# A change to a kernel

A Trainium2 kernel in raw Bass. Each change is traced through the code before it is run; then its result is given, and at the end why.

## The inputs

From the reference program:

~~~python
D_MODEL = 1024
BATCH = 1
SEQ = 1024
DEPTH = 1
N_META = 16
GRID_W = 64
BRANCH_W = D_MODEL // 2
D_MIX = 3 * BRANCH_W
NORM_EPS = 1e-6
NA_HD = 64
NA_HEADS = BRANCH_W // NA_HD
WIN_R = 8
WIN_C = 16
GLA_HEADS = 4
GLA_DV = BRANCH_W // GLA_HEADS
GLA_DK = GLA_DV // 2
GLA_KW = GLA_HEADS * GLA_DK
GLA_LR = 16
GLA_NORMALIZER = 16.0
GLA_CHUNK = 64
GLA_NORM_EPS = 1e-5
RW_N = 64
RW_HEADS = BRANCH_W // RW_N
RW_W_LORA = 64
RW_A_LORA = 64
RW_V_LORA = 32
RW_GN_EPS = 64e-5
CONV_W = 3
NA_COLS = 4 * BRANCH_W
GLA_COLS = 2 * GLA_KW + 2 * BRANCH_W + 2 * GLA_LR
RW_SHIFT_COLS = 3 * BRANCH_W + 2 * RW_W_LORA + 2 * RW_A_LORA
RW_COLS = RW_SHIFT_COLS + BRANCH_W
P_IN = NA_COLS + GLA_COLS + RW_COLS
_first_inputs = first_inputs
_narrow_inputs = first_inputs
DEPTH_2 = 2
N_MIXERS = 2
HEAD_DIM = 64
N_Q_HEADS = D_MODEL // HEAD_DIM
N_KV_HEADS = N_Q_HEADS // 4
GQA_GROUP = N_Q_HEADS // N_KV_HEADS
WINDOW = 128
BLOCK = 128
ROT_DIM = HEAD_DIM // 4
ROPE_THETA = 500000.0
def setup_inputs(seed=0):
    out = dict(first_inputs(seed))
    for name, value in second_inputs(seed + 1).items():
        if name != "x":
            out[name + "_2"] = value
    return out
def setup_inputs(seed=0):
    import zlib
    import numpy as np
    out = dict(_drawn_inputs(seed))
    spreads = {}
    factors = {'attn_sink_2': 64.0, 'lru_b_rgate_2': 55.421, 'lru_b_igate_2': 33.595}
    for name, (base, spread) in spreads.items():
        noise = np.random.default_rng([zlib.crc32(name.encode()), seed]).standard_normal(out[name].shape)
        drawn = base * np.exp(spread * noise) if base else spread * noise
        out[name] = __import__('jax').numpy.asarray(drawn.astype(out[name].dtype))
    for name, factor in factors.items():
        out[name] = (out[name] * factor).astype(out[name].dtype)
    return out
~~~

## The kernel

This version passes the check below. Parts that the changes do not touch are left out, as marked.

~~~python
from contextlib import ExitStack, contextmanager
import numpy as np
import concourse.bass as bass
from concourse import mybir
F32 = mybir.dt.float32
I32 = mybir.dt.int32
U32 = mybir.dt.uint32
ALU = mybir.AluOpType
ACT = mybir.ActivationFunctionType
AX = mybir.AxisListType
P = 128
D = 1024
KD = D // P
SEQ = 1024
META = 16
# ... lines 16 to 18 left out
COLS = X0 + SEQ
NT = SEQ // P
# ... lines 21 to 24 left out
BW = 512
# ... lines 26 to 36 left out
NE, FF, CAP = 16, 1024, 128
HALF_FF = FF // 2
SLABS = 24
# ... lines 40 to 42 left out
        self.sem, self.n = sem, 0
    def up(self, by=1):
        self.n += by
        return self.sem, by
    def now(self):
        return self.sem, self.n
# ... lines 49 to 62 left out
    def sb(self, name, shape, dt=F32):
        return self.own(name, shape, dt)
    def sem(self, name):
        t = Tally(self.ctx.enter_context(self.nc.semaphore(f"{name}_{self.number}")))
        self.tallies.append(t)
        return t
# ... lines 69 to 71 left out
        for first in [n for n in numbers if n - 1 not in numbers]:
# ... lines 73 to 82 left out
        st = Stage(k, sb, ctx)
# ... lines 84 to 86 left out
    gp, done = k.nc.gpsimd, k.constants_done
# ... lines 88 to 95 left out
        gp.affine_select(out=ap, in_=ap, compare_op=ALU.is_ge, fill=0.0, base=base, pattern=[[col, cols]],
                         channel_multiplier=part).then_inc(*done.up())
# ... lines 98 to 110 left out
    k.first = [sb(f"first_block{i}", [P, KD, P], F32) for i in range(2)]
# ... lines 112 to 117 left out
        xt, dump, stat = ([st.sb(f"{n}{u}", [P, w]) for u in range(4)]
                          for n, w in (("x_tile", D), ("squares", D), ("norm_stats", 2)))
# ... lines 120 to 123 left out
        scaled, turned, stored = st.sem("scaled"), st.sem("turned"), st.sem("hnT_stored")
        n = NT + 1
        rows = [P] * NT + [META]
# ... lines 127 to 190 left out
def project(pe, ps, w, src, spans, banks, out_rows=P):
# ... lines 192 to 223 left out
        qT = [st.sb(f"na_q{x}", [P, SEQ]) for x in range(2)]
# ... lines 225 to 232 left out
        s_sb = [st.sb(f"na_scores{u}", [P, 3 * P]) for u in range(6)]
        pT = [st.sb(f"na_probs_T{u}", [P, 3, P]) for u in range(6)]
        stat = [st.sb(f"na_stats{u}", [P, 4, 2]) for u in range(3)]
# ... lines 236 to 241 left out
        projected, copied, sig, gated = st.sem("projected"), st.sem("copied"), st.sem("gate_sigmoid"), st.sem("gated")
# ... lines 243 to 274 left out
        def bank(i):
            return ps[2 * (i // 2 % 3) + i % 2]
# ... lines 277 to 391 left out
        def turn_tensor(pe, p, i):
            pe.wait_ge(*taken(at[V, p][1] + 2))
            if i < 2:
                pe.wait_ge(*taken(at[K, p][1] + i - 1))
            else:
                pe.wait_ge(vcopied.sem, 5 * p + i - 1)
            for j in range(4 * i, 4 * i + 4):
                x = pe.transpose(turn_bank(p, i)[:, (j % 4) * P:(j % 4 + 1) * P], vT[:, j // 5, 4 * (j % 5):4 * (j % 5) + 4, :].rearrange("p a b -> p (a b)"),
                                 c["ident"][:, :])
            x.then_inc(*vturned.up())
# ... lines 402 to 633 left out
    back = slice(COLS - 1, X0 - 1, -1)
# ... lines 635 to 650 left out
        gd, up = st.sb("gla_gd", [48, COLS]), st.sb("gla_up", [48, 2 * P])
# ... lines 652 to 658 left out
        S = [st.sb(f"gla_state{d}", [P, NC + 2, P]) for d in range(2)]
# ... lines 660 to 663 left out
        made, emptied = st.sem("made"), [st.sem(f"emptied{b}") for b in range(3)]
        lowered, logged, logsig, summed = (st.sem(n) for n in ("lowered", "logged", "log_sigmoid", "summed"))
        grown, ended = st.sem("grown"), st.sem("ended")
        scored, masked, turned, turn_copied, outer, decayed, chain = (st.sem(n) for n in (
            "scored", "masked", "turned", "turn_copied", "outer", "decayed", "chain"))
# ... lines 669 to 681 left out
        def bank(*name):
            return ps[number[name] % 3]
# ... lines 684 to 1144 left out
        S, eps = st.sb("rw_state", [P, 2, CH]), st.sb("rw_eps", [P, 1])
# ... lines 1146 to 1152 left out
        projected, copied, mixed_in, ranked, lora, tanhed = (st.sem(n) for n in (
            "projected", "raw_copied", "convolved", "low_rank", "lora", "tanhed"))
# ... lines 1155 to 2162 left out
def load_out_project(sp, src, blocks, w, wt, xt, src_in, w_in, taken, beside=lambda t: None):
    wv = w.rearrange("(b p) n -> p b n", p=P)
    def rows(t):
# ... lines 2166 to 2189 left out
def block_one_out(k, ps, io, mix, X, sb):
    nc = k.nc
    with stage(k, sb) as st:
        BLOCKS, HALF_K, PAIRS = 12, 6, 4
        wt, first = st.sb("out_w", [P, BLOCKS, D]), st.sb("out_first", [P, BLOCKS, 4 * P])
        third = st.sb("out_third", [P, BLOCKS, 2 * P])
        w_sum, x_sum = st.sb("out_w_sums", [P, 3, HALF_K, 512]), st.sb("out_in_sums", [P, 4, HALF_K, P])
        kept, u4 = [st.sb(f"out_kept{i}", [P, 512]) for i in range(2)], st.sb("out_u4", [P, 512])
        dump, g, eps = wt[:, 0, :], st.sb("final_g", [P, D]), st.sb("rms_eps", [P, 1])
        h_rows = [st.sb(f"h_in{i}", [P, D]) for i in range(4)]
        stat = [st.sb(f"out_stats{i}", [P, 4]) for i in range(NT)]
# ... lines 2201 to 2206 left out
        made, joined, w_summed, x_summed, copied = (st.sem(n) for n in (
# ... lines 2208 to 2210 left out
        REST = ("s4b22", "s1t1", "s2t2", "s3t3", "22t4")
        PRODUCTS = [(0, "11"), (1, "11"), (0, "12b21"), (1, "12b21")] + [(p, n) for p in range(2) for n in REST] + [
            (p, n) for p in range(2, PAIRS) for n in ("11", "12b21", *REST)]
        LATER = ("x12", "u2", "u4", "12", "u3", "22", "x22", "x21", "21")
        JOINS = [(0, "x11"), (0, "11"), (1, "x11"), (1, "11")] + [(p, n) for p in range(2) for n in LATER] + [
            (p, n) for p in range(2, PAIRS) for n in ("x11", "11", *LATER)]
        W_SUMS = [f"{t}_{j}" for t in ("t1", "t2", "t3", "t4") for j in range(HALF_K)]
        X_SUMS = ("s1", "s2", "s4", "s3")
# ... lines 2219 to 2222 left out
        FREED = {(0, "22t4"): (0, "11"), (1, "s4b22"): (1, "11"), (1, "s1t1"): (0, "x12"),
# ... lines 2224 to 2228 left out
        def made_at(p, name):
            return PRODUCTS.index((p, name)) + 1
        def joined_at(p, name):
            return JOINS.index((p, name)) + 1
        def w_summed_at(name):
            return W_SUMS.index(name) + 1
        def x_summed_at(p, name):
            return len(X_SUMS) * p + X_SUMS.index(name) + 1
        bank = lambda p, name: ps[BANK[p][name]]
# ... lines 2238 to 2241 left out
        block = lambda p, r, down: rows_of(p)[:, HALF_K * down:HALF_K * down + HALF_K, row_cols(p, r)]
# ... lines 2243 to 2261 left out
        def tensor(pe):
            def raw(p, b):
# ... lines 2264 to 2292 left out
                pe.wait_ge(x_summed.sem, x_summed_at(p, "s4"))
# ... lines 2294 to 2302 left out
                pe.wait_ge(x_summed.sem, x_summed_at(p, "s3"))
# ... lines 2304 to 2306 left out
        def sum_inputs(en, p):
            a11, a12, a21, a22 = (block(p, r, down) for r in range(2) for down in range(2))
            if p < 2:
                for b in range(BLOCKS):
                    en.wait_ge(mix_in[b].sem, 16)
            else:
                en.wait_ge((third_in if p == 2 else fourth_in).sem, 16)
            if p:
                en.wait_ge(made.sem, made_at(p - 1, "s1t1"))
            en.tensor_tensor(x_sum[:, 0], a21, a22, ALU.add).then_inc(*x_summed.up())
            en.wait_ge(x_summed.sem, x_summed_at(p, "s1"))
            if p:
                en.wait_ge(made.sem, made_at(p - 1, "s2t2"))
            en.tensor_tensor(x_sum[:, 1], x_sum[:, 0], a11, ALU.subtract).then_inc(*x_summed.up())
            en.wait_ge(x_summed.sem, x_summed_at(p, "s2"))
            en.tensor_tensor(x_sum[:, 3], a12, x_sum[:, 1], ALU.subtract).then_inc(*x_summed.up())
            if p:
                en.wait_ge(made.sem, made_at(p - 1, "s3t3"))
            en.tensor_tensor(x_sum[:, 2], a11, a21, ALU.subtract).then_inc(*x_summed.up())
        def vector(ve):
            def sum_weights():
                for j in range(HALF_K):
                    if j:
                        for h in range(2):
                            ve.wait_ge(w_in[j][h].sem, 16)
                    else:
                        ve.wait_ge(*ahead[0])
                        ve.wait_ge(*ahead[1])
                    ve.tensor_tensor(weight(j, right), weight(j, right), weight(j, left), ALU.subtract).then_inc(*w_summed.up())
                for j in range(HALF_K):
                    ve.wait_ge(w_in[HALF_K + j][1].sem, 16)
                    ve.wait_ge(w_summed.sem, w_summed_at(f"t1_{j}"))
                    ve.tensor_tensor(w_sum[:, 0, j, :], weight(HALF_K + j, right), weight(j, right),
                                     ALU.subtract).then_inc(*w_summed.up())
                for j in range(HALF_K):
                    ve.wait_ge(w_summed.sem, w_summed_at(f"t2_{j}"))
                    ve.tensor_tensor(w_sum[:, 1, j, :], w_sum[:, 0, j, :], weight(j, left), ALU.subtract).then_inc(*w_summed.up())
                for j in range(HALF_K):
                    ve.wait_ge(w_in[HALF_K + j][0].sem, 16)
                    ve.tensor_tensor(w_sum[:, 2, j, :], w_sum[:, 0, j, :], weight(HALF_K + j, left),
                                     ALU.subtract).then_inc(*w_summed.up())
            def join(out, a, b, op=ALU.add):
                ve.tensor_tensor(out, a, b, op).then_inc(*joined.up())
            def first_joins(p):
                h = h_rows[2 * p % 4][:, left]
                ve.wait_ge(h_in[2 * p % 4].sem, 16 * (p // 2 + 1))
                ve.wait_ge(copied.sem, p + 1)
                join(h, kept[p % 2][:, :], h)
                ve.wait_ge(made.sem, made_at(p, "12b21"))
                ve.wait_ge(joined.sem, joined_at(p, "x11"))
# ... lines 2357 to 2366 left out
            def later_joins(p):
                u, upper, lower = kept[p % 2], h_rows[2 * p % 4], h_rows[(2 * p + 1) % 4]
                ve.wait_ge(made.sem, made_at(p, "s4b22"))
                join(upper[:, right], bank(p, "s4b22")[:, :], upper[:, right])
                ve.wait_ge(copied.sem, p + 1)
                ve.wait_ge(made.sem, made_at(p, "s2t2"))
                join(u[:, :], bank(p, "s2t2")[:, :], u[:, :])
                ve.wait_ge(joined.sem, joined_at(p, "u2"))
                join(u4[:, :], bank(p, "s1t1")[:, :], u[:, :])
                ve.wait_ge(joined.sem, joined_at(p, "u4"))
# ... lines 2377 to 2379 left out
                ve.wait_ge(made.sem, made_at(p, "s3t3"))
                join(u[:, :], bank(p, "s3t3")[:, :], u[:, :])
                join(u4[:, :], bank(p, "s3t3")[:, :], u4[:, :])
                ve.wait_ge(joined.sem, joined_at(p, "22"))
# ... lines 2384 to 2387 left out
                ve.wait_ge(made.sem, made_at(p, "22t4"))
                ve.wait_ge(joined.sem, joined_at(p, "x21"))
# ... lines 2390 to 2399 left out
        def scalar(ac):
            def keep(p):
                ac.wait_ge(made.sem, made_at(p, "11"))
                if p >= 2:
                    ac.wait_ge(joined.sem, joined_at(p - 2, "x21"))
                ac.activation(kept[p % 2][:, :], bank(p, "11")[:, :], ACT.Copy).then_inc(*copied.up())
            def squares(t, ready):
                s = stat[t]
                for h, name in ready:
                    ac.wait_ge(joined.sem, joined_at(t // 2, name))
                    cols = slice(512 * h, 512 * h + 512)
                    ac.activation(dump[:, cols], h_rows[t % 4][:, cols], ACT.Square, accum_out=s[:, h:h + 1]).then_inc(*squared.up())
# ... lines 2412 to 2418 left out
            for rows, h in ((range(1, HALF_K), 0), (range(HALF_K, BLOCKS), 0), (range(HALF_K, BLOCKS), 1), (range(1, HALF_K), 1)):
                for b in rows:
                    cols = slice(512 * h, 512 * h + 512)
                    ac.dma_start(wt[:, b, cols], wv[:, b, cols]).then_inc(*w_in[b][h].up(16))
# ... lines 2423 to 2432 left out
        def gpsimd(gp):
            gp.memset(eps[:, :], 1e-6).then_inc(*eps_set.up())
            for p in range(1, PAIRS):
                sum_inputs(gp, p)
# ... lines 2437 to 2441 left out
def mixer_out(k, ps, io, mix, blocks, w, layer, X, sb):
    pass
def transpose_x(nc, c, ps, X, xT, st, x_in=None):
    turned, even, odd = st.sem("x_turned"), st.sem("x_even_copied"), st.sem("x_odd_copied")
    def part(i):
        return xT[:, 4 * (i % 2):4 * (i % 2) + 4, (i // 2) * P:(i // 2 + 1) * P], \
            ps[i % 8][:, :].rearrange("p (b t) -> p b t", b=4)
    def tensor(pe):
        for i in range(2 * NT):
            t, h = i // 2, i % 2
            if x_in and h == 0:
                pe.wait_ge(*x_in[t].now())
            if i >= 8:
                pe.wait_ge((odd if h else even).sem, i // 2 - 3)
            for b in range(4):
                m = pe.transpose(ps[i % 8][:, b * P:b * P + P], X[:, t, (4 * h + b) * P:(4 * h + b + 1) * P],
                                 c["ident"][:, :])
            m.then_inc(*turned.up())
        pe.wait_ge(even.sem, NT)
        pe.wait_ge(odd.sem, NT)
    def scalar(ac):
        for i in range(0, 2 * NT, 2):
            ac.wait_ge(turned.sem, i + 1)
            ac.activation(*part(i), ACT.Copy).then_inc(*even.up())
    def vector(ve):
        for i in range(1, 2 * NT, 2):
            ve.wait_ge(turned.sem, i + 1)
            ve.tensor_copy(*part(i)).then_inc(*odd.up())
    tensor(nc.tensor)
    scalar(nc.scalar)
    vector(nc.vector)
def windowed_attention(k, c, ps, io, X, mix, sb):
    nc = k.nc
    with stage(k, sb) as st:
        HQ, HD, PAIRS = 16, 64, 8
        xT = st.sb("xT", [P, KD, SEQ])
        weights = st.sb("a_weights", [P, KD, D])
        flat = weights[:, :, :].rearrange("p k c -> p (k c)")
        wk = flat[:, 0:2048].rearrange("p (k c) -> p k c", k=KD)
        wv = flat[:, 2048:4096].rearrange("p (k c) -> p k c", k=KD)
        wq = [flat[:, 4096 + 2048 * i:6144 + 2048 * i].rearrange("p (k j c) -> p k j c", k=KD, j=2) for i in range(2)]
        rot, mask, sink = st.sb("rotate", [P, P]), st.sb("a_mask", [P, 3 * P]), st.sb("a_sink", [P, HQ])
        cos, sin = (st.sb(n, [P, SEQ]) for n in ("cos", "sin"))
        raw, tmp = (x[:, :, :].rearrange("p k c -> p (k c)") for x in k.first)
# ... lines 2486 to 2493 stand in the diff
        q_in, o_in, ln_in = [st.sem(f"a_wq_in{i}") for i in range(2)], st.sem("a_wo_in"), st.sem("ln_in")
        vmade, vtaken, projected, raw_copied, turned, cosined, sined, rotated = (st.sem(n) for n in (
            "v_made", "v_taken", "projected", "raw_copied", "rot_turned", "cosined", "sined", "rotated"))
        sunk, scored, chain, maxed, exped, inverted, spread = (st.sem(n) for n in (
            "sink_set", "scored", "chain", "maxed", "exped", "inverted", "spread"))
        p_turned, p_copied, pv, o_taken = (st.sem(n) for n in ("p_turned", "p_copied", "pv", "o_taken"))
# ... lines 2500 to 2505 stand in the diff
        blocks_of = lambda qb: range(max(qb - 1, 0), min(qb + 2, NT))
        width = lambda qb: P * len(blocks_of(qb))
        def out_step(i):
            t, j = (i - LAG) // 8, (i - LAG) % 8
            return (t, j // 4, 2 * (j % 4)) if 0 <= t < NT else None
        def norm_step(i, after):
# ... lines 2512 to 2518 stand in the diff
        def setup_gpsimd(gp):
            gp.memset(lst[:, 7:8], LN_EPS).then_inc(*g.up())
            gp.wait_ge(*g.now())
            gp.memset(mask[:, :], 0.0).then_inc(*g.up())
# ... lines 2523 to 2526 left out
        def setup_sync(sp):
            sp.dma_start(wk, w3[:, :, HQ * HD:HQ * HD + 256]).then_inc(*kv_in[0].up(16))
# ... lines 2529 to 2532 left out
            sp.dma_start(wv, w3[:, :, HQ * HD + 256:HQ * HD + 512]).then_inc(*kv_in[1].up(16))
            wo = io["attn_w_o_2"][0].rearrange("(e h j p) n -> h e p j n", e=2, h=2, p=HD)
            def out_weights(e):
                for h, half in enumerate(HALF):
# ... lines 2537 to 2543 stand in the diff
                        sp.dma_start(wq[q % 2][:, :, j, HD * e:HD * e + HD],
# ... lines 2545 to 2551 stand in the diff
            sp.dma_start(ln_b[:, :], io["ln_mix_b_2"][0].partition_broadcast(P)).then_inc(*ln_in.up(16))
        def part(m):
            tile = kT[:, m // 2, :] if m < 4 else qT[:, m // 2 - 2, :]
            return tile[:, 512 * (m % 2):512 * (m % 2) + 512]
        def side(s):
            return slice(512 * (s % 2), 512 * (s % 2) + 512)
        def tokens_of(s):
            return slice(512 * (ORDER[s] % 2), 512 * (ORDER[s] % 2) + 512)
        def main_bank(s):
            return ps[6] if s >= LATE else ps[s % 4]
        def turn_bank(s):
            return ps[7] if s >= LATE else ps[4 + s % 2]
        def product_tensor(pe, s, lo, hi):
# ... lines 2565 to 2580 stand in the diff
        def turn_tensor(pe, s):
            pe.wait_ge(raw_copied.sem, s + 1)
            if s == 0:
                pe.wait_ge(small_in.sem, 64)
            if s >= LATE:
                pe.wait_ge(sined.sem, s)
# ... lines 2587 to 2599 stand in the diff
                            pe.wait_ge(vtaken.sem, t - 1)
                        for d in range(KD):
# ... lines 2602 to 2620 stand in the diff
        def sin_vector(ve, s):
            ve.wait_ge(turned.sem, s + 1)
            ve.tensor_tensor(tmp[:, side(s)], turn_bank(s)[:, :], sin[:, tokens_of(s)], ALU.mult).then_inc(*sined.up())
# ... lines 2624 to 2636 stand in the diff
            for i in range(STEPS):
                if i in late_turn:
                    turn_tensor(pe, late_turn[i])
                if out_step(i):
# ... lines 2641 to 2648 left out
                    for b in (b0, b0 + 1):
                        x = pe.matmul(ps[6 + half][:, :], oT[:, b, t * P:(t + 1) * P],
                                      weights[:, b, 512 * half:512 * half + 512], start=b == 0, stop=b == KD - 1)
                    if b0 == 6:
                        x.then_inc(*out_made.up())
                if 3 <= i < n + 3:
                    u, qb, pair = items[i - 3]
                    pe.wait_ge(p_copied.sem, 2 * (i - 2))
                    for z, kb in enumerate(blocks_of(qb)):
                        for h, half in enumerate(HALF):
                            col = (2 * (pair // 4) + h) * HD
                            x = pe.matmul(ps[2 * u][half, 3 * P:], vt[:, kb, col:col + HD], pT[u][:, h, z * P:(z + 1) * P],
                                          start=z == 0, stop=kb == blocks_of(qb)[-1])
                    x.then_inc(*pv.up())
                if 2 <= i < n + 2:
                    u, qb, pair = items[i - 2]
                    for h in range(2):
                        pe.wait_ge(spread.sem, 2 * (i - 2) + h + 1)
                        for z in range(len(blocks_of(qb))):
                            x = pe.transpose(ps[2 * u + h][:, z * P:(z + 1) * P], s_sb[u][:, h, z * P:(z + 1) * P],
                                             c["ident"][:, :])
                        x.then_inc(*p_turned.up())
                if i < n:
# ... lines 2672 to 2674 left out
                    for h, half in enumerate(HALF):
                        x = pe.matmul(ps[2 * u + h][:, 0:width(qb)], qT[half, pair, qb * P:(qb + 1) * P],
# ... lines 2677 to 2680 left out
        def scalar(ac):
            ac.preload_act_table_set("natural_log_exp_and_others")
            ac.wait_ge(g.sem, g.n)
            for i in range(STEPS):
# ... lines 2685 to 2690 left out
                if 1 <= i < n + 1:
# ... lines 2692 to 2695 left out
                    for h in range(2):
                        ac.activation(s_sb[u][:, h, 0:w], s_sb[u][:, h, 0:w], ACT.Exp, bias=stat[u][:, 2 + h:3 + h],
                                      accum_out=stat[u][:, 4 + h:5 + h]).then_inc(*exped.up())
# ... lines 2699 to 2720 left out
        def vector(ve):
            ve.wait_ge(g.sem, g.n)
            ve.wait_ge(rotated.sem, LATE)
            for i in range(STEPS):
                if 1 <= i < n + 1:
                    u = items[i - 1][0]
                    ve.wait_ge(exped.sem, 2 * i)
                    ve.reciprocal(stat[u][:, 6:8], stat[u][:, 4:6]).then_inc(*inverted.up())
# ... lines 2729 to 2733 left out
                if i < n:
# ... lines 2735 to 2737 left out
                    for h in range(2):
                        head = 8 * (pair // 4) + 4 * h + pair % 4
                        ve.tensor_tensor_reduce(s_sb[u][:, h, 0:width(qb)], ps[2 * u + h][:, 0:width(qb)],
                                                mask[:, m0:m0 + width(qb)], HD ** -0.5, sink[:, head:head + 1], ALU.add,
                                                ALU.max, stat[u][:, h:h + 1]).then_inc(*chain.up())
                    ve.wait_ge(*chain.now())
                    ve.tensor_scalar(stat[u][:, 2:4], stat[u][:, 0:2], -1.0, None, ALU.mult).then_inc(*maxed.up())
                if i in late_cos:
                    cos_vector(ve, late_cos[i])
                if i in late_sin:
                    sin_vector(ve, late_sin[i])
                if out_step(i) and out_step(i)[2] == 6:
# ... lines 2750 to 2756 left out
                    ve.scalar_tensor_tensor(y[t % 2][:, s], X[:, t, s], ALPHA, ps[6 + half][:, :], ALU.mult, ALU.add,
                                            accum_out=lst[:, half:half + 1]).then_inc(*out_taken.up())
                t = norm_step(i, 0)
                if t is not None:
# ... lines 2761 to 2764 left out
                if t == NT - 1:
                    ve.wait_ge(*meaned.now())
                    ve.wait_ge(*out_taken.now())
                    ve.scalar_tensor_tensor(X[:, t, :], y[t % 2][:, :], lst[:, 3:4], ln_g, ALU.add, ALU.mult).then_inc(*scaled.up())
                    ve.wait_ge(*scaled.now())
                    ve.wait_ge(rooted.sem, NT)
                    ve.scalar_tensor_tensor(X[:, t, :], X[:, t, :], lst[:, 5:6], ln_b, ALU.mult, ALU.add).then_inc(*stored_last.up())
                t = norm_step(i, 2)
                if t is not None and t < NT - 1:
# ... lines 2774 to 2776 left out
                if t is not None and t < NT - 1:
# ... lines 2778 to 2780 left out
                    ve.tensor_tensor(y[t % 2][:, :], y[t % 2][:, :], ln_g[:, :], ALU.mult).then_inc(*scaled.up())
        def gpsimd(gp):
            def set_sink(i):
                u, qb, pair = items[i]
# ... lines 2785 to 2792 stand in the diff
                    if i >= 2:
                        gp.wait_ge(p_turned.sem, 2 * (i - 1))
                    set_sink(i + 1)
                t = norm_step(i, 4)
                if t is not None and t < NT - 1:
                    if t == 0:
                        gp.wait_ge(ln_in.sem, 32)
                    gp.wait_ge(scaled.sem, t + 1)
                    gp.tensor_tensor(X[:, t, :], y[t % 2][:, :], ln_b[:, :], ALU.add).then_inc(*stored.up())
        setup_gpsimd(nc.gpsimd)
        setup_sync(nc.sync)
        transpose_x(nc, c, ps, X, xT, st)
        qkv_tensor(nc.tensor)
        qkv_scalar(nc.scalar)
        qkv_vector(nc.vector)
        tensor(nc.tensor)
        scalar(nc.scalar)
        vector(nc.vector)
        gpsimd(nc.gpsimd)
def lru(k, c, ps, io, X, mix, sb):
    nc = k.nc
    with stage(k, sb) as st:
        BLK, N = 256, 4
        xT, gT = st.sb("xT", [P, KD, SEQ]), st.sb("l_gT", [P, KD, SEQ])
        wb = k.first + [st.sb("w_block2", [P, KD, P])]
        wg = st.sb("l_wg", [P, 2, 2, 2, BLK])
        raw, xc = st.sb("l_raw", [P, 2, SEQ + 3]), st.sb("l_xc", [P, 2, SEQ])
# ... lines 2820 to 2827 left out
        wo = xT
# ... lines 2829 to 2831 left out
        projected, raw_copied, convolved, gated_in, gates = (st.sem(n) for n in (
            "projected", "raw_copied", "convolved", "gates_in", "gates"))
        logged, scaled_in, decayed, tanhed, moved, united, rooted, first, scanned = (st.sem(n) for n in (
            "logged", "scaled_in", "decayed", "tanhed", "moved", "united", "rooted", "first", "scanned"))
# ... lines 2836 to 2846 left out
        def setup_gpsimd(gp):
            gp.memset(raw[:, :, :], 0.0).then_inc(*zeroed.up())
# ... lines 2849 to 2854 left out
        def setup_vector(ve):
            e, s, s2, acc = (x[:, :, :] for x in sm)
# ... lines 2857 to 2866 left out
            ve.tensor_tensor(s2, s, s, ALU.mult).then_inc(*series.up())
            ve.wait_ge(*series.now())
            ve.tensor_scalar(acc, s2, 1.0 / 19, None, ALU.mult).then_inc(*series.up())
            for j in (17, 15, 13, 11, 9, 7, 5, 3):
                ve.wait_ge(*series.now())
                ve.scalar_tensor_tensor(acc, acc, 1.0 / j, s2, ALU.add, ALU.mult).then_inc(*series.up())
# ... lines 2873 to 2880 left out
        def sync(sp):
            def block(m):
                n, kind, x = m // 4, m // 2 % 2, m % 2
                col = n * BLK + x * P + (0 if kind else D)
                if m >= 3:
                    sp.wait_ge(projected.sem, 2 * (m - 2))
                sp.dma_start(wb[m % 3][:, :, :], w3[:, :, col:col + P]).then_inc(*w_in[m % 3].up(16))
# ... lines 2888 to 2898 left out
            sp.wait_ge(projected.sem, 32)
# ... lines 2900 to 2905 left out
        def tensor(pe):
            def blocks(n, kind):
                for x in range(2):
# ... lines 2909 to 2914 left out
                    for out in project(pe, ps, wb[m % 3], xT, HALVES, 4 * kind + 2 * x):
                        out.then_inc(*projected.up())
            def gate_products(n):
                pe.wait_ge(wg_in.sem, 64 * (n + 1))
                pe.wait_ge(convolved.sem, 8 * (n + 1))
                pe.wait_ge(raw_copied.sem, 4 * (n + 1))
# ... lines 2921 to 3013 left out
        def vector(ve):
# ... lines 3015 to 3040 left out
            for n in range(N):
# ... lines 3042 to 3054 left out
                for u, (x, z) in enumerate(lanes):
                    at = 0 if z == 0 else SEQ - 1
                    back = slice(0, SEQ) if z == 0 else slice(SEQ - 1, None, -1)
# ... lines 3058 to 3068 left out
            for t in range(NT):
# ... lines 3070 to 3074 left out
                for h in range(2):
                    cols = slice(512 * h, 512 * h + 512)
# ... lines 3077 to 3104 left out
def moe(k, c, ps, io, layer, X, rows, out, sb):
    nc = k.nc
    with stage(k, sb) as st:
        x_rows, y_rows = rows
        ring, second = st.sb("ring", [P, SLABS, 2, HALF_FF]), st.sb("m_second_ring", [P, 4, 2, HALF_FF])
# ... lines 3110 to 3112 left out
        raw = [st.sb(f"m_logits{i}", [NE, P]) for i in range(3)]
# ... lines 3114 to 3116 left out
        stat, aff = [st.sb(f"m_st{i}", [P, 6]) for i in range(NT)], st.sb("m_aff_tiles", [P, NT, NE + 1])
# ... lines 3118 to 3123 left out
        turned, even, odd, logits, maxed, exped, inverted, affed, aff_turned, aff_taken = (st.sem(n) for n in (
# ... lines 3125 to 3142 left out
        made, kept, joined, w_summed, x_summed = (st.sem(n) for n in (
            "products", "first_kept", "joined", "weights_summed", "tokens_summed"))
        SEVEN = range(3, NE - 1)
        PRODUCTS = ("11", "s4b22", "s2t2", "s1t1", "s3t3", "12b21", "22t4")
        JOINS = ("u2", "u4", "12", "u3", "22", "11", "21")
        W_SUMS = ("t1_0", "t1_1", "t1_2", "t1_3", "t2_0", "t2_1", "t3_0", "t3_1", "t2_2", "t2_3", "t3_2", "t3_3",
                  "t4_0", "t4_1", "t4_2", "t4_3")
        X_SUMS = ("s1", "s3", "s2", "s4")
        EARLY = 4
        half_rows = KD // 2
        def made_at(e, name):
            return len(PRODUCTS) * (e - SEVEN[0]) + PRODUCTS.index(name) + 1
        def joined_at(e, name):
            return len(JOINS) * (e - SEVEN[0]) + JOINS.index(name) + 1
        def w_summed_at(e, name):
            return len(W_SUMS) * (e - SEVEN[0]) + W_SUMS.index(name) + 1
        def x_summed_at(e, name):
            return len(X_SUMS) * (e - SEVEN[0]) + X_SUMS.index(name) + 1
# ... lines 3161 to 3170 left out
        x_sum = lambda i: chosen[:, 2 * i:2 * i + 2, :].rearrange("p a (b t) -> p (a b) t", t=CH)
        first_bank = lambda e: ps[2 if e % 2 == 0 else 0]
        third_bank = lambda e: ps[0 if e % 2 == 0 else 2]
        first_kept, u2, u3, c22 = junk
# ... lines 3175 to 3178 left out
        t2 = lambda j: X[:, j, :]
        t3 = lambda j: X[:, half_rows + j, :]
# ... lines 3181 to 3183 left out
        def slab(e, i):
            if e in SEVEN and i < 16:
                down, right = ((0, 0), (0, 1), (1, 1), (1, 0))[i // 4]
# ... lines 3187 to 3214 left out
                sp.wait_ge(made.sem, made_at(e, "s4b22"))
                for i in range(8, 12):
                    load(e + 1, i)
                sp.wait_ge(made.sem, made_at(e, "s1t1"))
# ... lines 3219 to 3327 left out
                pe.wait_ge(x_summed.sem, x_summed_at(e, "s4"))
# ... lines 3329 to 3338 left out
                pe.wait_ge(joined.sem, joined_at(e, "u4"))
# ... lines 3340 to 3342 left out
                pe.wait_ge(joined.sem, joined_at(e, "u2"))
# ... lines 3344 to 3570 left out
        def vector(ve):
            ve.tensor_reduce(aff[:, 0, NE:], c["after"][:, :], AX.X, ALU.add).then_inc(*numbered.up())
# ... lines 3573 to 3635 left out
                ve.wait_ge(made.sem, made_at(e, "s2t2"))
# ... lines 3637 to 3644 left out
            def join(e):
                ve.wait_ge(made.sem, made_at(e, "s2t2"))
                ve.wait_ge(kept.sem, e - SEVEN[0] + 1)
                ve.tensor_tensor(u2[:, :], ps[1][:, :], first_kept[:, :], ALU.add).then_inc(*joined.up())
                sum_fourth(e, 0)
                sum_fourth(e, 1)
                ve.wait_ge(made.sem, made_at(e, "s1t1"))
                ve.wait_ge(joined.sem, joined_at(e, "u2"))
                ve.tensor_tensor(c22[:, :], first_bank(e)[:, :], u2[:, :], ALU.add).then_inc(*joined.up())
                ve.wait_ge(joined.sem, joined_at(e, "u4"))
                ve.tensor_tensor(c12, ps[3][:, :], c22[:, :], ALU.add).then_inc(*joined.up())
                sum_fourth(e, 2)
                sum_fourth(e, 3)
                ve.wait_ge(made.sem, made_at(e, "s3t3"))
                ve.tensor_tensor(u3[:, :], third_bank(e)[:, :], u2[:, :], ALU.add).then_inc(*joined.up())
                ve.tensor_tensor(c22[:, :], third_bank(e)[:, :], c22[:, :], ALU.add).then_inc(*joined.up())
                ve.wait_ge(made.sem, made_at(e, "12b21"))
                ve.tensor_tensor(first_kept[:, :], first_bank(e)[:, :], first_kept[:, :],
                                 ALU.add).then_inc(*joined.up())
                ve.wait_ge(joined.sem, joined_at(e, "11"))
                ve.tensor_tensor(c12, c12, first_kept[:, :], ALU.mult).then_inc(*acted.up())
                ve.wait_ge(sig.sem, 2 * e + 1)
                ve.wait_ge(*acted.now())
                ve.tensor_tensor(hid[:, 0:512], hid[:, 0:512], c12, ALU.mult).then_inc(*acted.up())
                ve.wait_ge(made.sem, made_at(e, "22t4"))
                ve.tensor_tensor(c21, u3[:, :], ps[1][:, :], ALU.subtract).then_inc(*joined.up())
                ve.wait_ge(joined.sem, joined_at(e, "21"))
                ve.tensor_tensor(c22[:, :], c22[:, :], c21, ALU.mult).then_inc(*acted.up())
                ve.wait_ge(sig.sem, 2 * e + 2)
                ve.wait_ge(*acted.now())
                ve.tensor_tensor(hid[:, 512:1024], hid[:, 512:1024], c22[:, :], ALU.mult).then_inc(*acted.up())
                if e + 1 in SEVEN:
                    for j in range(4):
                        sum_first(e + 1, j)
                    sum_pairs(e + 1)
# ... lines 3680 to 3790 left out
        def gpsimd(gp):
# ... lines 3792 to 3794 left out
            def sum_tokens(e):
                a = x_blocks(e)
                a11, a12, a21, a22 = (a[:, half_rows * right:half_rows * right + 4, tok[r]]
# ... lines 3798 to 3801 left out
                    gp.wait_ge(made.sem, made_at(e - 1, "s3t3"))
                gp.tensor_tensor(x_sum(0), a21, a22, ALU.add).then_inc(*x_summed.up())
                gp.tensor_tensor(x_sum(1), a11, a21, ALU.subtract).then_inc(*x_summed.up())
                gp.wait_ge(x_summed.sem, x_summed_at(e, "s1"))
                gp.tensor_tensor(x_sum(2), x_sum(0), a11, ALU.subtract).then_inc(*x_summed.up())
                gp.wait_ge(x_summed.sem, x_summed_at(e, "s2"))
# ... lines 3808 to 3873 left out
def phase(nc, k):
    @contextmanager
    def held():
        with ExitStack() as ctx:
            k.phases += 1
            yield lambda name, shape, dt, n=k.phases: ctx.enter_context(nc.sbuf_tensor(f"{name}_{n}", shape, dt))
# ... lines 3880 to 3884 left out
        ps = [ctx.enter_context(nc.psum_tensor(f"bank{i}", [P, 512], F32)) for i in range(8)]
# ... lines 3886 to 3939 left out
    rows = [nc.dram_tensor(name, (SEQ, D), F32, kind="Internal").ap() for name in ("x_rows", "y_rows")]
    program(nc, io, out, mix, rows)
    return _run(nc, [{f"in_{name}": a for name, a in arrays.items()}], core_ids=[0]).results[0]["out"]
~~~

## The check

Each version is built for the chip and then run in the instruction-level simulator with its race detector on. The run must end, and the outputs must be finite and agree with the reference within bounds. A version can fail by a data race, a semaphore race, a deadlock, NaN or inf, wrong values, a read of memory that it has not written, or a refusal by the build. The simulator fills memory that was never written with NaN and refuses most reads of bytes that still belong to an earlier tile. The race detector takes semaphore waits and drains, with what follows from them, as order. Queue order serves between TensorE's matmuls and transposes, except in the row-tile case below; on another engine it does not order a compute instruction's write after an earlier compute instruction's read, whatever the distance. It also counts as data races, when nothing orders them, two engines on one PSUM bank and 32-partition quadrant, reads included; two matmuls from different row tiles of one tiling mode into one bank and quadrant; and two Pool instructions in which different Q7 cores both read or both write the same 16 partitions, the cores being counted from each operand's start partition. A wait on an engine's compute instruction covers its earlier compute instructions. Most reads of SBUF or PSUM bytes last written under another tensor's name are refused, padding included.

## Change 1, to the kernel above

~~~diff
--- before.py
+++ after.py
@@ -2486,8 +2486,14 @@
         y, ln_g, ln_b = (cos, sin), raw, tmp
         kT, qT = st.sb("ak", [P, 2, SEQ]), st.sb("aq", [P, PAIRS, SEQ])
         vt, oT = st.sb("av", [P, NT, 4 * HD]), xT
-        s_sb, pT, stat = ([st.sb(f"a_{n}{u}", shape) for u in range(3)] for n, shape in (
-            ("s", [P, 2, 3 * P + 1]), ("pT", [P, 2, 3 * P]), ("st", [P, 8])))
+        S_COLS, P_COLS = 2 * (3 * P + 1), 2 * 3 * P
+        shared, stat = st.sb("a_shared", [P, 3 * KD * 256]), [st.sb(f"a_st{u}", [P, 8]) for u in range(3)]
+        s_sb = [shared[:, S_COLS * u:S_COLS * u + S_COLS].rearrange("p (h c) -> p h c", h=2) for u in range(3)]
+        pT = [shared[:, 3 * S_COLS + P_COLS * u:3 * S_COLS + P_COLS * u + P_COLS].rearrange("p (h c) -> p h c", h=2)
+              for u in range(3)]
+        x_sum = [shared[:, 2048 * i:2048 * i + 2048].rearrange("p (k t) -> p k t", k=4) for i in range(3)]
+        x_sum.append(qT[:, 6:8, :].rearrange("p a (b t) -> p (a b) t", b=2))
+        w_sum, kept, u4 = st.sb("a_w_sums", [P, 4, 4, P]), st.sb("a_kept", [P, 512]), st.sb("a_u4", [P, 512])
         lst = st.sb("ln_stats", [P, 8])
         w3 = w_blocks(io["attn_w_qkv_2"][0])
         g, small_in, kv_in = st.sem("a_setup"), st.sem("a_small_in"), [st.sem(f"a_w{n}_in") for n in "kv"]
@@ -2500,6 +2506,25 @@
         out_made, out_taken, totalled, l_chain, meaned, squared, rooted, shifted, normed, scaled, stored = (st.sem(n) for n in (
             "out_made", "out_taken", "totalled", "ln_chain", "meaned", "squared", "rooted", "shifted", "normed", "scaled", "stored"))
         stored_last = st.sem("stored_last")
+        made, joined, copied, w_summed, x_summed = (st.sem(n) for n in (
+            "products", "joined", "first_kept", "weights_summed", "inputs_summed"))
+        SEVENS = 4
+        PRODUCTS = ("11", "12b21", "s4b22", "s1t1", "s2t2", "s3t3", "22t4")
+        JOINS, OUTS = ("u2", "u4", "u3"), ("11", "12", "22", "21")
+        W_SUMS = ("s1", "s2", "s4", "s3")
+        X_SUMS = ("t1", "t2", "t3", "t4")
+        FREED = {"s2t2": (0, None), "s3t3": (0, "11"), "22t4": (0, "12"), "11": (-1, "u4"), "12b21": (-1, "u2"),
+                 "s4b22": (-1, "u3"), "s1t1": (-1, "21")}
+        made_at = lambda p, name: 7 * p + PRODUCTS.index(name) + 1
+        def joined_at(p, name):
+            return (raw_copied.sem, 4 * p + OUTS.index(name) + 1) if name in OUTS else (joined.sem, 3 * p + JOINS.index(name) + 1)
+        w_summed_at = lambda p, name: 4 * p + W_SUMS.index(name) + 1
+        x_summed_at = lambda name: X_SUMS.index(name) + 1
+        bank = lambda p, name: ps[(made_at(p, name) - 1) % 4]
+        first, second = slice(0, 512), slice(512, 1024)
+        def block(p, x, down):
+            rows = slice(4 * down, 4 * down + 4)
+            return wk[:, rows, x * P:x * P + P] if p == 0 else wq[(p - 1) % 2][:, rows, x, :]
         items = [(i % 3, i // PAIRS, i % PAIRS) for i in range(NT * PAIRS)]
         n = len(items)
         LAG = 11
@@ -2512,7 +2537,7 @@
             t, j = (i - after - LAG) // 8, (i - after - LAG) % 8
             return t if 0 <= t < NT and j == 7 else None
         STEPS = LAG + 8 * NT + 6
-        ORDER, LATE = [*range(17), 18, 17, 19], 18
+        ORDER, LATE = [4 * p + m for p in range(SEVENS) for m in (0, 1, 3, 2)] + [16, 18, 17, 19], 18
         late_products = {0: (18, 0, 3), 1: (18, 3, 6), 2: (18, 6, 8), 3: (19, 0, 2), 4: (19, 2, 3), 5: (19, 3, 5),
                          6: (19, 5, 6), 7: (19, 6, 8)}
         late_turn, late_copy, late_cos, late_sin = {4: 18, 9: 19}, {3: 18, 8: 19}, {3: 18, 8: 19}, {4: 18, 9: 19}
@@ -2537,7 +2562,7 @@
                     sp.dma_start(weights[half, 4 * e:4 * e + 4, :], wo[h, e]).then_inc(*o_in.up(16))
             for q in range(4):
                 if q >= 2:
-                    sp.wait_ge(projected.sem, 4 * q)
+                    sp.wait_ge(made.sem, made_at(q - 1, "22t4"))
                 col = (q // 2) * 512 + (q % 2) * 128
                 for e in range(2):
                     for j in range(2):
@@ -2545,7 +2570,7 @@
                                      w3[:, :, col + 256 * e + HD * j:col + 256 * e + HD * j + HD]).then_inc(*q_in[q % 2].up(16))
             sp.wait_ge(vmade.sem, NT)
             out_weights(0)
-            sp.wait_ge(projected.sem, 20)
+            sp.wait_ge(projected.sem, 4)
             out_weights(1)
             sp.wait_ge(rotated.sem, 20)
             sp.dma_start(ln_g[:, :], io["ln_mix_g_2"][0].partition_broadcast(P)).then_inc(*ln_in.up(16))
@@ -2565,16 +2590,14 @@
             m = ORDER[s]
             t = m // 2
             if lo == 0:
-                if s == 0:
-                    pe.wait_ge(kv_in[0].sem, 16)
-                if m >= 4 and m % 4 == 0:
-                    pe.wait_ge(q_in[(m // 4 - 1) % 2].sem, 64 * ((m // 4 - 1) // 2 + 1))
+                if s == 4 * SEVENS:
+                    pe.wait_ge(q_in[1].sem, 128)
                 if s >= LATE:
                     pe.wait_ge(raw_copied.sem, s)
-                elif s >= 4:
-                    pe.wait_ge(raw_copied.sem, s - 3)
+                else:
+                    pe.wait_ge(*joined_at(SEVENS - 1, "u4" if s == 4 * SEVENS else "u2"))
             for d in range(lo, hi):
-                w = wk[:, d, t * P:(t + 1) * P] if t < 2 else wq[(t // 2 - 1) % 2][:, d, t % 2, :]
+                w = wq[1][:, d, t % 2, :]
                 x = pe.matmul(main_bank(s)[:, :], w, xT[:, d, tokens_of(s)], start=d == 0, stop=d == KD - 1)
             if hi == KD:
                 x.then_inc(*projected.up())
@@ -2587,13 +2610,43 @@
             elif s >= 2:
                 pe.wait_ge(sined.sem, s - 1)
             pe.matmul(turn_bank(s)[:, :], rot[:, :], raw[:, side(s)]).then_inc(*turned.up())
+        def block_product(pe, p, name, weights, x):
+            back, join = FREED[name]
+            if join is None:
+                pe.wait_ge(copied.sem, p + 1)
+            elif p + back >= 0:
+                pe.wait_ge(*joined_at(p + back, join))
+            for j in range(4):
+                m = pe.matmul(bank(p, name)[:, :], weights[:, j, :], x[:, j, :], start=j == 0, stop=j == 3)
+            m.then_inc(*made.up())
         def qkv_tensor(pe):
-            for s in range(LATE + 1):
-                if s < LATE:
-                    product_tensor(pe, s, 0, KD)
-                if s >= 1:
+            b11, b21, b22 = xT[:, 0:4, first], xT[:, 4:8, first], xT[:, 4:8, second]
+            for p in range(SEVENS):
+                s = 4 * p
+                if p == 0:
+                    pe.wait_ge(kv_in[0].sem, 16)
+                else:
+                    pe.wait_ge(q_in[(p - 1) % 2].sem, 64 * ((p - 1) // 2 + 1))
+                block_product(pe, p, "11", block(p, 0, 0), b11)
+                if p:
+                    turn_tensor(pe, s - 2)
+                block_product(pe, p, "12b21", block(p, 0, 1), b21)
+                if p:
                     turn_tensor(pe, s - 1)
-                if s == 3:
+                pe.wait_ge(w_summed.sem, w_summed_at(p, "s4"))
+                block_product(pe, p, "s4b22", w_sum[:, 3], b22)
+                pe.wait_ge(x_summed.sem, x_summed_at("t1"))
+                block_product(pe, p, "s1t1", w_sum[:, 0], x_sum[0])
+                turn_tensor(pe, s)
+                pe.wait_ge(x_summed.sem, x_summed_at("t2"))
+                block_product(pe, p, "s2t2", w_sum[:, 1], x_sum[1])
+                pe.wait_ge(x_summed.sem, x_summed_at("t3"))
+                pe.wait_ge(w_summed.sem, w_summed_at(p, "s3"))
+                block_product(pe, p, "s3t3", w_sum[:, 2], x_sum[2])
+                turn_tensor(pe, s + 1)
+                pe.wait_ge(x_summed.sem, x_summed_at("t4"))
+                block_product(pe, p, "22t4", block(p, 1, 1), x_sum[3])
+                if p == 0:
                     pe.wait_ge(kv_in[1].sem, 16)
                     for t in range(NT):
                         if t >= 2:
@@ -2602,19 +2655,30 @@
                             x = pe.matmul(ps[6 + t % 2][:, 0:256], xT[:, d, t * P:(t + 1) * P], wv[:, d, :], start=d == 0,
                                           stop=d == KD - 1)
                         x.then_inc(*vmade.up())
+            s = 4 * SEVENS
+            product_tensor(pe, s, 0, KD)
+            turn_tensor(pe, s - 2)
+            product_tensor(pe, s + 1, 0, KD)
+            for i in range(s - 1, LATE):
+                turn_tensor(pe, i)
         def copy_scalar(ac, s):
-            ac.wait_ge(projected.sem, s + 1)
-            if s >= 2:
-                ac.wait_ge(turned.sem, s - 1)
-                ac.wait_ge(cosined.sem, s - 1)
+            ac.wait_ge(projected.sem, s + 1 - 4 * SEVENS)
+            ac.wait_ge(raw_copied.sem, s)
+            ac.wait_ge(turned.sem, s - 1)
+            ac.wait_ge(cosined.sem, s - 1)
             ac.activation(raw[:, side(s)], main_bank(s)[:, :], ACT.Copy).then_inc(*raw_copied.up())
         def qkv_scalar(ac):
-            for s in range(LATE):
-                copy_scalar(ac, s)
-                if s == 3:
+            for p in range(SEVENS):
+                ac.wait_ge(made.sem, made_at(p, "11"))
+                if p:
+                    ac.wait_ge(*joined_at(p - 1, "21"))
+                ac.activation(kept[:, :], bank(p, "11")[:, :], ACT.Copy).then_inc(*copied.up())
+                if p == 0:
                     for t in range(NT):
                         ac.wait_ge(vmade.sem, t + 1)
                         ac.activation(vt[:, t, :], ps[6 + t % 2][:, 0:256], ACT.Copy).then_inc(*vtaken.up())
+            for s in range(4 * SEVENS, LATE):
+                copy_scalar(ac, s)
         def cos_vector(ve, s):
             ve.wait_ge(raw_copied.sem, s + 1)
             ve.tensor_tensor(part(ORDER[s]), raw[:, side(s)], cos[:, tokens_of(s)], ALU.mult).then_inc(*cosined.up())
@@ -2624,13 +2688,76 @@
             ve.wait_ge(*sined.now())
             ve.wait_ge(cosined.sem, s + 1)
             ve.tensor_tensor(part(ORDER[s]), part(ORDER[s]), tmp[:, side(s)], ALU.add).then_inc(*rotated.up())
+        def sum_inputs(ve):
+            b11, b12, b21, b22 = (xT[:, 4 * down:4 * down + 4, cols] for down in range(2) for cols in (first, second))
+            ve.tensor_tensor(x_sum[0], b12, b11, ALU.subtract).then_inc(*x_summed.up())
+            ve.wait_ge(*x_summed.now())
+            ve.tensor_tensor(x_sum[1], b22, x_sum[0], ALU.subtract).then_inc(*x_summed.up())
+            ve.wait_ge(*x_summed.now())
+            ve.tensor_tensor(x_sum[2], x_sum[1], b11, ALU.subtract).then_inc(*x_summed.up())
+            ve.tensor_tensor(x_sum[3], x_sum[1], b21, ALU.subtract).then_inc(*x_summed.up())
+        def sum_weights(gp, p):
+            a11, a12, a21, a22 = (block(p, x, down) for x in range(2) for down in range(2))
+            if p:
+                gp.wait_ge(q_in[(p - 1) % 2].sem, 64 * ((p - 1) // 2 + 1))
+                gp.wait_ge(made.sem, made_at(p - 1, "s1t1"))
+            else:
+                gp.wait_ge(kv_in[0].sem, 16)
+            gp.tensor_tensor(w_sum[:, 0], a21, a22, ALU.add).then_inc(*w_summed.up())
+            gp.wait_ge(w_summed.sem, w_summed_at(p, "s1"))
+            if p:
+                gp.wait_ge(made.sem, made_at(p - 1, "s2t2"))
+            gp.tensor_tensor(w_sum[:, 1], w_sum[:, 0], a11, ALU.subtract).then_inc(*w_summed.up())
+            gp.wait_ge(w_summed.sem, w_summed_at(p, "s2"))
+            gp.tensor_tensor(w_sum[:, 3], a12, w_sum[:, 1], ALU.subtract).then_inc(*w_summed.up())
+            if p:
+                gp.wait_ge(made.sem, made_at(p - 1, "s3t3"))
+            gp.tensor_tensor(w_sum[:, 2], a11, a21, ALU.subtract).then_inc(*w_summed.up())
+        def join(ve, out, a, b, op=ALU.add):
+            ve.tensor_tensor(out, a, b, op).then_inc(*joined.up())
+        def join_raw(ve, s, a, b, op=ALU.add):
+            if s >= 2:
+                ve.wait_ge(turned.sem, s - 1)
+                ve.wait_ge(cosined.sem, s - 1)
+            ve.tensor_tensor(raw[:, side(s)], a, b, op).then_inc(*raw_copied.up())
         def qkv_vector(ve):
+            sum_inputs(ve)
             ve.wait_ge(small_in.sem, 64)
-            for s in range(LATE + 1):
-                if s < LATE:
-                    cos_vector(ve, s)
-                if s >= 1:
+            for p in range(SEVENS):
+                s = 4 * p
+                if p:
+                    sin_vector(ve, s - 2)
+                ve.wait_ge(copied.sem, p + 1)
+                ve.wait_ge(made.sem, made_at(p, "12b21"))
+                join_raw(ve, s, bank(p, "12b21")[:, :], kept[:, :])
+                cos_vector(ve, s)
+                if p:
                     sin_vector(ve, s - 1)
+                sin_vector(ve, s)
+                ve.wait_ge(*joined_at(p, "11"))
+                ve.wait_ge(made.sem, made_at(p, "s2t2"))
+                join(ve, kept[:, :], bank(p, "s2t2")[:, :], kept[:, :])
+                ve.wait_ge(*joined_at(p, "u2"))
+                join(ve, u4[:, :], bank(p, "s1t1")[:, :], kept[:, :])
+                ve.wait_ge(*joined_at(p, "u4"))
+                join_raw(ve, s + 1, bank(p, "s4b22")[:, :], u4[:, :])
+                cos_vector(ve, s + 1)
+                ve.wait_ge(made.sem, made_at(p, "s3t3"))
+                join_raw(ve, s + 2, bank(p, "s3t3")[:, :], u4[:, :])
+                join(ve, kept[:, :], bank(p, "s3t3")[:, :], kept[:, :])
+                cos_vector(ve, s + 2)
+                sin_vector(ve, s + 1)
+                ve.wait_ge(*joined_at(p, "u3"))
+                ve.wait_ge(made.sem, made_at(p, "22t4"))
+                join_raw(ve, s + 3, kept[:, :], bank(p, "22t4")[:, :], ALU.subtract)
+                cos_vector(ve, s + 3)
+            s = 4 * SEVENS
+            sin_vector(ve, s - 2)
+            cos_vector(ve, s)
+            sin_vector(ve, s - 1)
+            cos_vector(ve, s + 1)
+            sin_vector(ve, s)
+            sin_vector(ve, s + 1)
         def tensor(pe):
             pe.wait_ge(rotated.sem, LATE)
             pe.wait_ge(vtaken.sem, NT)
@@ -2785,8 +2912,11 @@
                 head = 8 * (pair // 4) + pair % 4
                 gp.tensor_copy(s_sb[u][:, :, width(qb):width(qb) + 1],
                                sink[:, head:head + 5:4].unsqueeze(2)).then_inc(*sunk.up())
+            for p in range(SEVENS):
+                sum_weights(gp, p)
             gp.wait_ge(small_in.sem, 64)
             gp.wait_ge(g.sem, g.n)
+            gp.wait_ge(made.sem, made_at(SEVENS - 1, "22t4"))
             set_sink(0)
             for i in range(STEPS):
                 if i + 1 < n:
~~~

### Trace

1. Hunks in order.
 - Buffers: `s_sb`, `pT` become views of `shared` [P, 6144]; `x_sum[0..2]` alias it; `x_sum[3]` aliases `qT[:, 6:8]`; new `w_sum`, `kept`, `u4`.
 - Semaphores `made`, `joined`, `copied`, `w_summed`, `x_summed`, with tables `FREED`, `OUTS` and the index functions; `raw_copied` now counts joins too.
 - `ORDER` permuted to m = 0, 1, 3, 2 per group.
 - sync: `q >= 2` waits on `made`; `out_weights(1)` waits `projected` 4.
 - `product_tensor`: only s = 16..19 remain, reading `wq[1]`.
 - `block_product`, new `qkv_tensor`, banks 0-3 for products, 4-5 for rotation, 6-7 for V.
 - `copy_scalar`, `qkv_scalar`: `kept` copy, V copies, s = 16, 17.
 - vector: `sum_inputs`, `join`, `join_raw`, new `qkv_vector`; gpsimd: `sum_weights`.
 - gpsimd: `sum_weights` and a `made` wait before `set_sink(0)`.

2. Shapes and space. `S_COLS` = 770 and `P_COLS` = 768, so 3·770 + 3·768 = 4614 columns, within 6144; `x_sum` takes 3·2048 = 6144 exactly. `qT[:, 6:8, :]` rearranged gives [P, 4, 512]. Growth: 24576 + 8192 + 2048 + 2048 − 18456 = 18408 B. The total also includes constants that are left out, so it cannot be formed; the visible tensors of this stage with a 32 KiB X come to about 203,000 B of about 212,800. No overflow is shown.

3. Is the algebra right? `block(p, x, down)` gives a11, a12, a21, a22 as output half by K half. s1 = a21+a22, s2 = s1−a11, s4 = a12−s2, s3 = a11−a21. t1 = b12−b11, t2 = b22−t1, t3 = t2−b11 = b22−b12, t4 = t2−b21. The outputs are c11 = 11+12b21, c12 = u4+s4b22, c22 = u4+s3t3, c21 = u3−22t4. With `ORDER` 0, 1, 3, 2 these go to m = 0 (c11), 1 (c12), 3 (c22), 2 (c21). The algebra is correct.

4. PSUM banks: `(7p+idx) % 4`. For p = 0: 11→0, 12b21→1, s4b22→2, s1t1→3, s2t2→0, s3t3→1, 22t4→2. For p = 1: 11→3, 12b21→0, s4b22→1, s1t1→2. Does each overwrite wait for the reader? s2t2 waits `copied` p+1; s3t3 waits "11"; 22t4 waits "12"; the next 11 waits u4, the reader of s1t1; the next 12b21 waits u2; the next s4b22 waits u3, which also covers the "22" join before it; the next s1t1 waits "21". At p = 3, s1t1 is in bank 0 and s2t2 in bank 1; products 16 and 17 use `ps[0]` and `ps[1]` and wait u4 and u2. Closed.

5. `raw_copied` has two incrementers, vector for 1..16 and scalar from 17. Can they mix? `copy_scalar(16)` has `ac.wait_ge(raw_copied.sem, s)` = 16, so the vector's sixteen come first. No semaphore race there.

6. Deadlock check, middle trip p = 1, s = 4. PE: 11 needs u4 of p = 0; `turn_tensor(2)` needs `raw_copied` 3 and `sined` 1; 12b21; `turn_tensor(3)` needs `raw_copied` 4 and `sined` 2. Vector at p = 1: `sin_vector(2)` needs `turned` 3, `join_raw(4)` needs `turned` 3 and `cosined` 3, `sin_vector(4)` needs `turned` 5, produced by `turn_tensor(4)` after s1t1, itself needing `raw_copied` 5 and `sined` 3. Each is issued beforehand. First trip: `sin_vector(0)` needs `turn_tensor(0)`, after s1t1, which needs `x_summed` 1, `w_summed` 3 through s4b22, `raw_copied` 1 and the small loads. Tail: turn 14, product 17, then turns 15, 16, 17 against sin 14, cos 16, sin 15, cos 17, sin 16, sin 17. No cycle.

7. Weights. Sync's q = 2 overwrites `wq[0]` after `made_at(1, "22t4")`; the Pool reads for p = 1 end before that, since s3t3 waits `w_summed_at(p, "s3")`, the last sum. `w_sum` slots are refilled after s1t1, s2t2 and s3t3 of p−1. `wk` is overwritten after `vmade` NT, which follows 22t4 of p = 0. Closed.

8. `kept` and `u4` on the vector queue: u2 overwrites `kept` after waiting "11"; u3 overwrites it after the u4 wait; the scalar refills after "21". `u4` at p+1 waits u2 of p+1, which covers the earlier "22" read. Closed.

9. Aliases. `cos_vector(16)` writes `qT[:, 6]` over `x_sum[3]`; it waits `raw_copied` 17, the scalar copy after `projected` 1, a PE product after the last 22t4. `set_sink(0)` writes `shared` after `made_at(3, "22t4")`. Closed.

10. First reads of `xT` on the vector queue. `qkv_vector` now starts with `sum_inputs(ve)`, whose first line is `ve.tensor_tensor(x_sum[0], b12, b11, ALU.subtract)`, with no wait before it. b11 and b12 are `xT[:, 0:4, first]` and `xT[:, 0:4, second]`. Who writes those rows? In `transpose_x`, `part(i)` for even i is blocks 0:4, written by the scalar engine: `ac.activation(*part(i), ACT.Copy).then_inc(*even.up())`. The vector engine writes only blocks 4:8.

11. Does anything order those scalar writes before the vector read? The vector's last wait in `transpose_x` is `ve.wait_ge(turned.sem, 16)`. That is PE's i = 15. Before it PE waited `(odd if h else even).sem, i // 2 - 3`: i = 14 needed `even` ≥ 4, i = 15 needed `odd` ≥ 4. So `turned` 16 implies `even` ≥ 4 only: scalar copies i = 0, 2, 4, 6, tokens 0..511. b12 needs i = 8, 10, 12, 14, tokens 512..1023, that is `even` = 8. The waits `pe.wait_ge(even.sem, NT)` and `pe.wait_ge(odd.sem, NT)` are on the PE queue, after its last transpose increments `turned`, so they do not reach the vector engine.

12. Could another wait come between? `transpose_x` is printed whole, `qkv_vector` and `sum_inputs` are in the diff, and the calls between them emit only on PE and scalar. The wait for `small_in` comes after `sum_inputs` and is a DMA count. The Trainium skill's overview states that engines run in parallel and synchronize only through semaphores, so no queue position covers this. The old vector code touched first `raw` after `raw_copied`, downstream of PE's wait on `even`; that protection no longer precedes the read.

13. The remaining reads in `sum_inputs`: b22 and b21 are rows 4:8 written by the vector itself; the `x_summed` wait after the first subtract covers those earlier copies. So the unordered pair is the scalar's writes of `xT[:, 0:4, 512:1024]` against the vector's read of b12. The PE reads of `xT` are ordered by its own waits.

14. Weighing. Banks, aliases, counts and algebra close. The one fault is the unordered scalar-write and vector-read on SBUF `xT`, present on every schedule because no wait connects them, whether or not the values come out right. It precedes every product that uses the sums. A space refusal stays a small unseen possibility. The forecast is a data race.

Verdict before the run: it fails with a data race (chance of passing: 4 in 100).

### Result

The version failed with a data race.

~~~text
RaceCondition: Single-core race (core 0)
READ(xT_8) without proper synchronization with prior op WRITE(xT_8) which is Activation instruction #1094, but this READ is only synchronized with Activation instructions through #1093.
Prior Instruction I-18076 : ACT Activation wait:S[x_turned_8]>=9 out=[dt.float32@xT_8_set+512:[[8192, 128], [1024, 4], [1, 128]]] in=[dt.float32@bank0_set:[[512, 128], [1, 512]], 0, 1, 0] func=ActivationFunctionType.Copy  update:S[x_even_copied_8]++1
Current Instruction I-18443 : DVE TensorTensor out=[dt.float32@a_shared_8_set:[[6144, 128], [1, 2048]]] in=[dt.float32@xT_8_set+512:[[8192, 128], [1024, 4], [1, 512]], dt.float32@xT_8_set:[[8192, 128], [1024, 4], [1, 512]]] op=AluOpType.subtract  update:S[inputs_summed_8]++1
~~~

## Trying a fix

Steps 10 to 12 found this fault. Activation instruction #1094, ending `x_turned_8`>=9, is `transpose_x`'s i = 8 copy at `xT_8` column 512; the DVE subtract reads b12 there but is ordered only through #1093. The vector needs all NT counts of `even`, a semaphore local to `transpose_x`, so its own function supplies the wait.

~~~diff
--- before.py
+++ after.py
@@ -2468,4 +2468,5 @@
             ve.wait_ge(turned.sem, i + 1)
             ve.tensor_copy(*part(i)).then_inc(*odd.up())
+        ve.wait_ge(even.sem, NT)
     tensor(nc.tensor)
     scalar(nc.scalar)
~~~

`even` rises exactly NT times, so its full count orders every scalar copy before `sum_inputs`; the vector's own rows 4:8 are covered by the first `x_summed` wait. Every vector copy precedes the new wait, and the last `turned` count already needs four scalar copies, so no cycle arises, here or in another caller of `transpose_x`. No space changes. The remaining risk is a hidden race or a bound missed by the seven-product rounding. Chance of passing: 87 in 100.

The patched version passed the check.

The run confirms that the wait for all eight `even` counts orders the scalar copies before `sum_inputs`, and that no second fault was hidden under the check's rules; the patched version was not run on a chip. The patch cures the fault and keeps all of change 1. Sitting at the end of `transpose_x`, the wait also holds the vector queue in any other caller, where it may be more order than needed.

## Why change 1 failed

The rule that decides the case is on the Trainium skill's architecture page: the engines run in parallel and synchronize only through semaphores, so a wait on PE's queue does not by itself hold the vector engine. Before change 1 the vector engine read no `xT` in the QKV part: it started from `raw` behind `raw_copied`, downstream of PE's wait on `even`. A chip could read stale tokens here too; that was not run.

The trace in hindsight. Steps 10 to 12 decided it, and they hold: step 11's count, "`turned` 16 implies `even` ≥ 4 only", marks the last covered copy. Step 2 could not form the space total because constants are left out; the run reached the simulator, so that doubt is settled for this build. The patched version differs by one wait, so the simulator also accepts the banks, aliases, counts and ordering closed in steps 3 to 9; that says nothing about the chip. Step 13's cover for b21 and b22 is borne out too: the patch adds no wait on `odd`, and the detector raised nothing on those reads. The trace named no second fault, and none appeared.

To carry over. When a change makes an engine read directly a buffer that several engines fill, count which writers its own waits cover, directly or through what those waits imply; a completion wait on another engine's queue, such as PE's `even` wait, holds the new reader only if the reader waits for something that engine does after that wait.
